# A change to a kernel

A Trainium2 kernel in Tile. Each change is traced through the code before it is run; then its result is given, and at the end why.

## The inputs

From the reference program:

~~~python
D_MODEL = 1024
BATCH = 1
SEQ = 512
DEPTH = 1
DEC_BATCH = 1
DEC_SEQ = 256
PAST_LEN = 128
HEAD_DIM = 64
N_HEADS_A = 8
N_HEADS_B = 4
N_HEADS_TOTAL = N_HEADS_A + N_HEADS_B
DILATED_BRANCHES = ((128, 1), (512, 4), (2048, 16))
A_WIDTH = N_HEADS_A * HEAD_DIM
B_QK_WIDTH = N_HEADS_B * 2 * HEAD_DIM
B_V_WIDTH = N_HEADS_B * 2 * HEAD_DIM
IN_WIDTH = 3 * A_WIDTH + 2 * B_QK_WIDTH + B_V_WIDTH
MIX_WIDTH = A_WIDTH + B_V_WIDTH
NUM_BUCKETS = 32
MAX_DISTANCE = 1024
Q_BLOCK = 128
N_KEYS = 128
N_EXPERTS = N_KEYS * N_KEYS
PEER_HEADS = 8
D_KEY = 256
D_KEY_HALF = D_KEY // 2
PEER_TOPK = 16
TOKEN_CHUNK = 128
NORM_EPS = 1e-6
NEG_INF = -1e30
ATTN_SCALE = HEAD_DIM ** -0.5
kernel_name = 'hymba_dilated_diff_peer_encoder'
_drawn_inputs = setup_inputs
def setup_inputs(seed: int = 0) -> dict:
    key = jax.random.key(seed)
    ks = jax.random.split(key, 20)
    f32 = jnp.float32
    def gain(k, shape):
        return 1.0 + 0.01 * jax.random.normal(k, shape, f32)
    return {
        'x_prompt': jax.random.normal(ks[0], (BATCH, SEQ, D_MODEL), f32),
        'x_sample': jax.random.normal(ks[1], (DEC_BATCH, DEC_SEQ, D_MODEL), f32),
        'rel_bias': 0.1 * jax.random.normal(ks[2], (NUM_BUCKETS, N_HEADS_TOTAL), f32),
        'attn_norm_g': gain(ks[3], (DEPTH, D_MODEL)),
        'w_in': jax.random.normal(ks[4], (DEPTH, D_MODEL, IN_WIDTH), f32) * D_MODEL ** -0.5,
        'q_norm_a': gain(ks[5], (DEPTH, HEAD_DIM)),
        'k_norm_a': gain(ks[6], (DEPTH, HEAD_DIM)),
        'q_norm_b': gain(ks[7], (DEPTH, HEAD_DIM)),
        'k_norm_b': gain(ks[8], (DEPTH, HEAD_DIM)),
        'lambda_q1': 0.1 * jax.random.normal(ks[9], (DEPTH, HEAD_DIM), f32),
        'lambda_k1': 0.1 * jax.random.normal(ks[10], (DEPTH, HEAD_DIM), f32),
        'lambda_q2': 0.1 * jax.random.normal(ks[11], (DEPTH, HEAD_DIM), f32),
        'lambda_k2': 0.1 * jax.random.normal(ks[12], (DEPTH, HEAD_DIM), f32),
        'diff_norm_g': gain(ks[13], (DEPTH, 2 * HEAD_DIM)),
        'w_out': jax.random.normal(ks[14], (DEPTH, MIX_WIDTH, D_MODEL), f32) * MIX_WIDTH ** -0.5,
        'ffn_norm_g': gain(ks[15], (DEPTH, D_MODEL)),
        'peer_w_q': jax.random.normal(ks[16], (DEPTH, D_MODEL, PEER_HEADS * D_KEY), f32) * D_MODEL ** -0.5,
        'peer_sub_keys': jax.random.normal(ks[17], (DEPTH, 2, N_KEYS, D_KEY_HALF), f32) * D_KEY_HALF ** -0.5,
        'peer_u': jax.random.normal(ks[18], (DEPTH, N_EXPERTS, D_MODEL), f32) * D_MODEL ** -0.5,
        'peer_v': jax.random.normal(ks[19], (DEPTH, N_EXPERTS, D_MODEL), f32) * D_MODEL ** -0.5,
    }
def setup_inputs(seed=0):
    import zlib
    import numpy as np
    out = dict(_drawn_inputs(seed))
    spreads = {}
    factors = {'attn_norm_g': 6.214,
     'q_norm_a': 8.0,
     'k_norm_a': 8.0,
     'q_norm_b': 8.0,
     'k_norm_b': 8.0,
     'lambda_q1': 7.3,
     'lambda_k1': 8.0,
     'diff_norm_g': 8.0,
     'ffn_norm_g': 8.0,
     'peer_w_q': 4.334,
     'peer_sub_keys': 4.288,
     'peer_u': 4.779,
     'peer_v': 4.278,
     'lambda_q2': 8.0,
     'lambda_k2': 8.0}
    for name, (base, spread) in spreads.items():
        noise = np.random.default_rng([zlib.crc32(name.encode()), seed]).standard_normal(out[name].shape)
        drawn = base * np.exp(spread * noise) if base else spread * noise
        out[name] = __import__('jax').numpy.asarray(drawn.astype(out[name].dtype))
    for name, factor in factors.items():
        out[name] = (out[name] * factor).astype(out[name].dtype)
    return out
~~~

## The kernel

This version passes the check below.

~~~python
import math
from contextlib import ExitStack
import numpy as np
import concourse.bass as bass
import concourse.tile as tile
from concourse import mybir
from concourse._compat import with_exitstack
F32 = mybir.dt.float32
F32R = mybir.dt.float32r
U32 = mybir.dt.uint32
AF = mybir.ActivationFunctionType
OP = mybir.AluOpType
AX = mybir.AxisListType
PSUM = bass.MemoryType.PSUM
DRAM = bass.MemoryType.DRAM
P = 128
D = 1024
DC = D // P
HD = 64
NHA = 8
NHB = 4
NH = NHA + NHB
TOPK = 16
PH = 8
NK = 128
NPK = PH * TOPK
EPS = 1e-6
SPAN = 512
NREL = 2 * SPAN
LAM0 = 0.8 - 0.6 * math.exp(-0.3 * 0)
SEQS = ((0, 4), (4, 2))
NT = 6
DENSE = 4
@with_exitstack
def tile_kernel(ctx, tc, xs_in, relb, onehot, logm, g1, w_in, gqk, lamv, gdiff, w_out, g2, g2row,
                w_q, skT, uT, uv, out_p, out_s, dbg=None):
    nc = tc.nc
    V, S, G, T = nc.vector, nc.scalar, nc.gpsimd, nc.tensor
    def f(ap):
        return ap.bitcast(F32)
    const = ctx.enter_context(tc.tile_pool(name="const", bufs=1))
    dram = ctx.enter_context(tc.tile_pool(name="dram", bufs=1, space=DRAM))
    def mm3(ps, ah, al, bh, bl, start, stop):
        T.matmul(ps, ah, bh, start=start, stop=False)
        T.matmul(ps, ah, bl, start=False, stop=False)
        T.matmul(ps, al, bh, start=False, stop=stop)
    ident = const.tile([P, P], F32, name="ident")
    G.memset(ident, 0.0)
    G.affine_select(out=ident, in_=ident, compare_op=OP.not_equal, fill=1.0, base=0,
                    pattern=[[-1, P]], channel_multiplier=1)
    iota_r = const.tile([P, P], F32, name="iota_r")
    G.iota(iota_r, pattern=[[1, P]], base=0, channel_multiplier=0, allow_small_or_imprecise_dtypes=True)
    mhalf = const.tile([P, 32], F32, name="mhalf")
    V.memset(mhalf, -0.5)
    g1c = const.tile([P, DC], F32, name="g1c")
    nc.sync.dma_start(g1c, g1)
    g2c = const.tile([P, DC], F32, name="g2c")
    nc.sync.dma_start(g2c, g2)
    gqk_c = const.tile([P, 4], F32, name="gqk_c")
    nc.sync.dma_start(gqk_c, gqk)
    gd_c = const.tile([P, 1], F32, name="gd_c")
    nc.sync.dma_start(gd_c, gdiff)
    V.tensor_scalar(gd_c, gd_c, 1.0 - LAM0, None, op0=OP.mult)
    gq_c = const.tile([P, 2], F32, name="gq_c")
    for m in range(2):
        V.tensor_scalar(gq_c[:, m:m + 1], gqk_c[:, 2 * m:2 * m + 1], HD ** -0.5, None, op0=OP.mult)
    lamc = const.tile([P, 1], F32, name="lamc")
    bias_d = dram.tile([NH, P, NREL], F32, name="bias_d")
    x1_d = [dram.tile([P, D], F32, name=f"x1_d{t}") for t in range(NT)]
    with tc.tile_pool(name="setup", bufs=1) as sp, tc.tile_pool(name="setup_ps", bufs=2, space=PSUM) as pp:
        lv = sp.tile([P, 4, HD], F32, name="lv")
        nc.sync.dma_start(lv, bass.AP(tensor=lamv.tensor, offset=lamv.offset, ap=[[0, P], [HD, 4], [1, HD]]))
        lsum = sp.tile([P, 2], F32, name="lsum")
        lscr = sp.tile([P, 2, HD], F32, name="lscr")
        V.tensor_tensor(lscr[:, 0], lv[:, 0], lv[:, 1], op=OP.mult)
        V.tensor_tensor(lscr[:, 1], lv[:, 2], lv[:, 3], op=OP.mult)
        V.tensor_reduce(lsum, lscr, axis=AX.X, op=OP.add)
        S.activation(lsum, lsum, AF.Exp)
        V.tensor_tensor(lamc, lsum[:, 0:1], lsum[:, 1:2], op=OP.subtract)
        V.tensor_scalar(lamc, lamc, LAM0, None, op0=OP.add)
        rb = sp.tile([32, NH], F32, name="rb")
        nc.sync.dma_start(rb, relb)
        oh = sp.tile([32, NREL], F32, name="oh")
        nc.sync.dma_start(oh, onehot)
        lm = sp.tile([NH, NREL], F32, name="lm")
        nc.sync.dma_start(lm, logm)
        bsum = sp.tile([NH, NREL], F32, name="bsum")
        for m in range(2):
            pb = pp.tile([P, 512], F32, name="pb")
            T.matmul(pb[:NH], rb, oh[:, m * 512:(m + 1) * 512], start=True, stop=True)
            V.tensor_tensor(bsum[:, m * 512:(m + 1) * 512], pb[:NH], lm[:, m * 512:(m + 1) * 512], op=OP.add)
        nc.sync.dma_start(bias_d, bsum[:, None, :].to_broadcast([NH, P, NREL]))
    front = ctx.enter_context(ExitStack())
    ps_mm = front.enter_context(tc.tile_pool(name="ps_mm", bufs=2, space=PSUM))
    ps_o = front.enter_context(tc.tile_pool(name="ps_o", bufs=2, space=PSUM))
    ps_tr = front.enter_context(tc.tile_pool(name="ps_tr", bufs=2, space=PSUM))
    ps_pl = front.enter_context(tc.tile_pool(name="ps_pl", bufs=2, space=PSUM))
    def split(hi, lo, raw, low=None):
        S.copy(hi, raw)
        (low or G).tensor_tensor(lo, raw, f(hi), op=OP.subtract)
    def norm_transpose(xt, gcol, dst_hi, dst_lo, c0, pool, xs_out=None):
        ss = pool.tile([P, 1], F32, name="ss")
        scr = pool.tile([P, D], F32, name="nscr")
        S.activation(scr, xt, AF.Square, accum_out=ss)
        ms = pool.tile([P, 1], F32, name="ms")
        V.tensor_scalar(ms, ss, 1.0 / D, EPS, op0=OP.mult, op1=OP.add)
        rs = pool.tile([P, 1], F32, name="rs")
        G.tensor_tensor(rs, ms, mhalf[:, :1], op=OP.pow)
        xs = xs_out if xs_out is not None else scr
        V.tensor_scalar(xs, xt, rs, None, op0=OP.mult)
        for h in range(2):
            pt = ps_tr.tile([P, 512], F32, name="pt")
            for k in range(4):
                T.transpose(pt[:, k * P:(k + 1) * P], xs[:, (4 * h + k) * P:(4 * h + k + 1) * P], ident)
            for k in range(4):
                d = 4 * h + k
                S.activation(dst_hi[:, d, c0:c0 + P], pt[:, k * P:(k + 1) * P], AF.Copy, scale=gcol[:, d:d + 1])
                V.scalar_tensor_tensor(dst_lo[:, d, c0:c0 + P], pt[:, k * P:(k + 1) * P], gcol[:, d:d + 1],
                                       f(dst_hi[:, d, c0:c0 + P]), op0=OP.mult, op1=OP.subtract)
    seq_of = [(0, t) for t in range(4)] + [(1, t) for t in range(2)]
    at = front.enter_context(ExitStack())
    projp = at.enter_context(tc.tile_pool(name="projp", bufs=1))
    proj = projp.tile([P, NT, 6, 512], F32, name="proj")
    hrs = projp.tile([P, NT, 4, 8], F32, name="hrs")
    xtp = front.enter_context(ExitStack())
    xtpool = xtp.enter_context(tc.tile_pool(name="xtp", bufs=1))
    xT = [[xtpool.tile([P, DC, n * P], F32R, name=f"xT{m}{i}") for i in range(2)]
          for m, (_, n) in enumerate(SEQS)]
    with tc.tile_pool(name="inp", bufs=2) as ip, tc.tile_pool(name="wst", bufs=1) as wp:
        for t in range(NT):
            xt = ip.tile([P, D], F32, name="xt")
            nc.sync.dma_start(xt, xs_in[t * P:(t + 1) * P, :])
            m, tt = seq_of[t]
            norm_transpose(xt, g1c, xT[m][0], xT[m][1], tt * P, ip)
        for nb in range(6):
            wh, wl = [], []
            for hf in range(2):
                raw = wp.tile([P, 4, 512], F32, name="wraw", bufs=2)
                nc.sync.dma_start(raw, w_in[hf * 512:(hf + 1) * 512, nb * 512:(nb + 1) * 512]
                                  .rearrange("(k p) n -> p k n", p=P))
                h_ = wp.tile([P, 4, 512], F32R, name="wh", bufs=3)
                l_ = wp.tile([P, 4, 512], F32R, name="wl", bufs=3)
                for k in range(4):
                    split(h_[:, k], l_[:, k], raw[:, k])
                wh.append(h_)
                wl.append(l_)
            for t in range(NT):
                m, tt = seq_of[t]
                cs = slice(tt * P, (tt + 1) * P)
                ps = ps_mm.tile([P, 512], F32, name="pmm")
                for d in range(DC):
                    mm3(ps, xT[m][0][:, d, cs], xT[m][1][:, d, cs], wh[d // 4][:, d % 4], wl[d // 4][:, d % 4],
                        d == 0, d == DC - 1)
                S.copy(proj[:, t, nb], ps)
                if nb in (2, 5):
                    continue
                qb = nb if nb < 2 else nb - 1
                sq = ip.tile([P, 8, HD], F32, name="sq")
                S.activation(sq.rearrange("p h d -> p (h d)"), ps, AF.Square)
                hs = ip.tile([P, 8], F32, name="hs")
                V.tensor_reduce(hs, sq, axis=AX.X, op=OP.add)
                V.tensor_scalar(hs, hs, 1.0 / HD, EPS, op0=OP.mult, op1=OP.add)
                G.tensor_tensor(hrs[:, t, qb], hs, mhalf[:, :8], op=OP.pow)
    xtp.close()
    mixs = ctx.enter_context(ExitStack())
    mixp = mixs.enter_context(tc.tile_pool(name="mixp", bufs=1, side="right"))
    mixT = [mixp.tile([P, DC, n * P], F32, name=f"mixT{m}") for m, (_, n) in enumerate(SEQS)]
    with tc.tile_pool(name="att", bufs=2) as ap_, tc.tile_pool(name="att1", bufs=1) as ap1:
        def qk_planes(t0, n, blk, col, gq, gk):
            qh = ap_.tile([P, 512], F32R, name="qh", bufs=4)
            kh = ap_.tile([P, 512], F32R, name="kh", bufs=4)
            kl = ap_.tile([P, 512], F32R, name="kl", bufs=4)
            w = n * P
            pq = ps_pl.tile([P, 512], F32, name="pl")
            pk = ps_pl.tile([P, 512], F32, name="pl")
            for pd, b, e in ((pq, blk, V), (pk, blk + 1, G)):
                qb = b if b < 2 else b - 1
                dup = ap_.tile([P, 4, 2, HD], F32, name=f"dup{b % 3}")
                e.tensor_tensor(dup[:, :n], proj[:, t0:t0 + n, b, None, col:col + HD].to_broadcast([P, n, 2, HD]),
                                hrs[:, t0:t0 + n, qb, col // HD, None, None].to_broadcast([P, n, 2, HD]), op=OP.mult)
                for i in range(n):
                    T.transpose(pd[:, i * P:(i + 1) * P], dup[:, i].rearrange("p a d -> p (a d)"), ident)
            S.activation(kh[:, :w], pk[:, :w], AF.Copy, scale=gk)
            V.scalar_tensor_tensor(kl[:, :w], pk[:, :w], gk, f(kh[:, :w]), op0=OP.mult, op1=OP.subtract)
            S.activation(qh[:, :w], pq[:, :w], AF.Copy, scale=gq)
            V.scalar_tensor_tensor(qh[HD:, :w], pq[HD:, :w], gq[HD:], f(qh[HD:, :w]), op0=OP.mult, op1=OP.subtract)
            return qh, kh, kl
        def probs(planes, q, n, toe):
            qh, kh, kl = planes
            w = n * P
            ps = ps_mm.tile([P, 512], F32, name="pmm")
            T.matmul(ps[:, :w], qh[:, q * P:(q + 1) * P], kh[:, :w], start=True, stop=False)
            T.matmul(ps[:, :w], qh[:, q * P:(q + 1) * P], kl[:, :w], start=False, stop=True)
            sc = ap_.tile([P, 512], F32, name="sc", bufs=4)
            mx = ap_.tile([P, 1], F32, name="mx", bufs=8)
            V.tensor_tensor_reduce(sc[:, :w], ps[:, :w], toe[:, 384 - P * q:384 - P * q + w], -1.0, 3.0e38,
                                   OP.add, OP.min, mx)
            pr = ap_.tile([P, 512], F32, name="pr", bufs=4)
            sm = ap_.tile([P, 1], F32, name="sm", bufs=8)
            S.activation(pr[:, :w], sc[:, :w], AF.Exp, bias=mx, scale=-1.0, accum_out=sm)
            rc = ap_.tile([P, 1], F32, name="rc", bufs=8)
            V.reciprocal(rc, sm)
            return pr, rc
        def transpose_probs(pr, q, n):
            pth = ap_.tile([P, 4, P], F32R, name="pth", bufs=4)
            ptl = ap_.tile([P, 4, P], F32R, name="ptl", bufs=4)
            pt = ps_tr.tile([P, 512], F32, name="pt")
            for k in range(n):
                T.transpose(pt[:, k * P:(k + 1) * P], pr[:, k * P:(k + 1) * P], ident)
            ptv = pt[:, :n * P].rearrange("p (k q) -> p k q", q=P)
            S.copy(pth[:, :n], ptv)
            V.tensor_tensor(ptl[:, :n], ptv, f(pth[:, :n]), op=OP.subtract)
            return pth, ptl
        def toeplitz(h):
            toe = ap_.tile([P, 896], F32, name="toe")
            nc.sync.dma_start(toe, bass.AP(tensor=bias_d.tensor, offset=bias_d.offset + h * P * NREL + 127,
                                           ap=[[NREL - 1, P], [1, 896]]))
            return toe
        for m, (t0, n) in enumerate(SEQS):
            w = n * P
            vh = ap1.tile([P, 4, 512], F32R, tag="vh", name="vah")
            vl = ap1.tile([P, 4, 512], F32R, tag="vl", name="val")
            for i in range(n):
                split(vh[:, i], vl[:, i], proj[:, t0 + i, 2])
            for pair in range(4):
                for hh in range(2):
                    h = 2 * pair + hh
                    po = ps_o.tile([P, 512], F32, name="pmm")
                    toe = toeplitz(h)
                    planes = qk_planes(t0, n, 0, h * HD, gq_c[:, 0:1], gqk_c[:, 1:2])
                    for q in range(n):
                        pr, rc = probs(planes, q, n, toe)
                        pn = ap_.tile([P, 512], F32, name="pn", bufs=4)
                        G.tensor_scalar(pn[:, :w], pr[:, :w], rc, 1.0, op0=OP.mult, op1=OP.mult)
                        pth, ptl = transpose_probs(pn, q, n)
                        vc = slice(pair * P, (pair + 1) * P)
                        for k in range(n):
                            mm3(po[:, q * P:(q + 1) * P], vh[:, k, vc], vl[:, k, vc], pth[:, k], ptl[:, k],
                                k == 0, k == n - 1)
                    hs = slice(hh * HD, (hh + 1) * HD)
                    S.copy(mixT[m][hs, pair, :w], po[hs, :w])
            bh = ap1.tile([P, 4, 512], F32R, tag="vh", name="vbh")
            bl = ap1.tile([P, 4, 512], F32R, tag="vl", name="vbl")
            for i in range(n):
                split(bh[:, i], bl[:, i], proj[:, t0 + i, 5])
            for h in range(NHB):
                toe = toeplitz(NHA + h)
                pl1 = qk_planes(t0, n, 3, (2 * h) * HD, gq_c[:, 1:2], gqk_c[:, 3:4])
                pl2 = qk_planes(t0, n, 3, (2 * h + 1) * HD, gq_c[:, 1:2], gqk_c[:, 3:4])
                po = ps_o.tile([P, 512], F32, name="pmm")
                for q in range(n):
                    p1, r1 = probs(pl1, q, n, toe)
                    p2, r2 = probs(pl2, q, n, toe)
                    pn = ap_.tile([P, 512], F32, name="pn", bufs=4)
                    G.tensor_scalar(pn[:, :w], p2[:, :w], r2, lamc, op0=OP.mult, op1=OP.mult)
                    V.scalar_tensor_tensor(pn[:, :w], p1[:, :w], r1, pn[:, :w], op0=OP.mult, op1=OP.subtract)
                    pth, ptl = transpose_probs(pn, q, n)
                    qs = slice(q * P, (q + 1) * P)
                    for k in range(n):
                        mm3(po[:, qs], pth[:, k], ptl[:, k], bh[:, k, h * P:(h + 1) * P],
                            bl[:, k, h * P:(h + 1) * P], k == 0, k == n - 1)
                pov = po[:, :w].rearrange("p (q d) -> p q d", d=P)
                sq = ap_.tile([P, 4, P], F32, name="osq")
                S.activation(sq[:, :n].rearrange("p q d -> p (q d)"), po[:, :w], AF.Square)
                hs = ap_.tile([P, 4], F32, name="ohs")
                V.tensor_reduce(hs[:, :n], sq[:, :n], axis=AX.X, op=OP.add)
                V.tensor_scalar(hs[:, :n], hs[:, :n], 1.0 / P, EPS, op0=OP.mult, op1=OP.add)
                hr = ap_.tile([P, 4], F32, name="ohr")
                G.tensor_tensor(hr[:, :n], hs[:, :n], mhalf[:, :n], op=OP.pow)
                on = ap_.tile([P, 4, P], F32, name="on")
                V.tensor_tensor(on[:, :n], pov, hr[:, :n, None].to_broadcast([P, n, P]), op=OP.mult)
                pt = ps_tr.tile([P, 512], F32, name="pt")
                for q in range(n):
                    T.transpose(pt[:, q * P:(q + 1) * P], on[:, q], ident)
                S.activation(mixT[m][:, 4 + h, :w], pt[:, :w], AF.Copy, scale=gd_c)
    at.close()
    late = ctx.enter_context(tc.tile_pool(name="late", bufs=1, side="left"))
    x2T = [[late.tile([P, DC, n * P], F32R, name=f"x2T{m}{i}") for i in range(2)] for m, (_, n) in enumerate(SEQS)]
    x2 = [late.tile([P, D], F32, name=f"x2_{t}") for t in range(NT)]
    if dbg is not None and "mix" in dbg:
        for m, (t0, n) in enumerate(SEQS):
            nc.sync.dma_start(dbg["mix"][:, :, t0 * P:(t0 + n) * P], mixT[m])
    with tc.tile_pool(name="outp", bufs=2) as op_, tc.tile_pool(name="wo", bufs=1) as wp:
        g2b = op_.tile([P, D], F32, name="g2b", bufs=1)
        nc.sync.dma_start(g2b, bass.AP(tensor=g2row.tensor, offset=g2row.offset, ap=[[0, P], [1, D]]))
        oh_ = wp.tile([P, DC, D], F32R, name="woh")
        ol_ = wp.tile([P, DC, D], F32R, name="wol")
        for d in range(DC):
            raw = op_.tile([P, D], F32, name="woraw")
            nc.sync.dma_start(raw, w_out[d * P:(d + 1) * P, :])
            split(oh_[:, d], ol_[:, d], raw)
        for t in range(NT):
            m, tt = seq_of[t]
            cs = slice(tt * P, (tt + 1) * P)
            xt = op_.tile([P, D], F32, name="xt2", bufs=1)
            nc.sync.dma_start(xt, xs_in[t * P:(t + 1) * P, :])
            x1 = op_.tile([P, D], F32, name="x1")
            mh = op_.tile([P, DC, P], F32R, name="mh", bufs=1)
            ml = op_.tile([P, DC, P], F32R, name="ml", bufs=1)
            split(mh, ml, mixT[m][:, :, cs])
            for h in range(2):
                hs = slice(h * 512, (h + 1) * 512)
                ps = ps_mm.tile([P, 512], F32, name="pmm")
                for d in range(DC):
                    mm3(ps, mh[:, d], ml[:, d], oh_[:, d, hs], ol_[:, d, hs],
                        d == 0, d == DC - 1)
                V.tensor_tensor(x1[:, hs], ps, xt[:, hs], op=OP.add)
            nc.sync.dma_start(x1_d[t], x1)
            norm_transpose(x1, g2c, x2T[m][0], x2T[m][1], tt * P, op_, xs_out=x2[t])
            G.tensor_tensor(x2[t], x2[t], g2b, op=OP.mult)
    if dbg is not None and "x1" in dbg:
        for t in range(NT):
            nc.sync.dma_start(dbg["x1"][t * P:(t + 1) * P], x1_d[t])
    mixs.close()
    eidx = [late.tile([P, NPK], U32, name=f"eidx{t}") for t in range(NT)]
    gate = [late.tile([P, NPK], F32, name=f"gate{t}") for t in range(NT)]
    with tc.tile_pool(name="rt1", bufs=1) as rp1:
      with tc.tile_pool(name="rt", bufs=2) as rp:
        sk = [rp1.tile([P, 2, P], F32R, name=f"sk{i}") for i in range(2)]
        skr = rp1.tile([P, 2, P], F32, name="skr")
        nc.sync.dma_start(skr, skT.rearrange("z k n -> k z n"))
        split(sk[0], sk[1], skr)
        tv = [rp1.tile([P, PH, 2, TOPK], F32, name=f"tv{t}") for t in range(NT)]
        ti = [rp1.tile([P, PH, 2, TOPK], U32, name=f"ti{t}") for t in range(NT)]
        for wb in range(8):
            raw = rp.tile([P, DC, 256], F32, name="wqraw")
            nc.sync.dma_start(raw, w_q[:, wb * 256:(wb + 1) * 256].rearrange("(k p) n -> p k n", p=P))
            qh_ = rp.tile([P, DC, 256], F32R, name="wqh")
            ql_ = rp.tile([P, DC, 256], F32R, name="wql")
            for d in range(0, DC, 2):
                split(qh_[:, d:d + 2], ql_[:, d:d + 2], raw[:, d:d + 2])
            for pz in (2 * wb, 2 * wb + 1):
                p_, z = divmod(pz, 2)
                ws = slice(z * P, (z + 1) * P)
                qT = {}
                for m, (t0, n) in enumerate(SEQS):
                    w = n * P
                    ps = ps_mm.tile([P, 512], F32, name="pmm")
                    for d in range(DC):
                        mm3(ps[:, :w], qh_[:, d, ws], ql_[:, d, ws], x2T[m][0][:, d], x2T[m][1][:, d],
                            d == 0, d == DC - 1)
                    hh = rp.tile([P, 512], F32R, name=f"qTh{m}")
                    ll = rp.tile([P, 512], F32R, name=f"qTl{m}")
                    S.copy(hh[:, :w], ps[:, :w])
                    V.tensor_tensor(ll[:, :w], ps[:, :w], f(hh[:, :w]), op=OP.subtract)
                    pt = ps_tr.tile([P, 512], F32, name="pt")
                    for i in range(n):
                        cs = slice(i * P, (i + 1) * P)
                        mm3(pt[:, cs], hh[:, cs], ll[:, cs], sk[0][:, z], sk[1][:, z], True, True)
                    sc = rp.tile([P, 4, NK], F32, name=f"sc{m}", bufs=4)
                    S.copy(sc[:, :n].rearrange("p t k -> p (t k)"), pt[:, :w])
                    for i in range(n):
                        t = t0 + i
                        a, b = tv[t][:, p_, z, 0:8], tv[t][:, p_, z, 8:16]
                        s2 = rp.tile([P, NK], F32, name="s2", bufs=3)
                        V.max(a, sc[:, i])
                        V.max_index(ti[t][:, p_, z, 0:8], a, sc[:, i])
                        V.match_replace(s2, a, sc[:, i], -3.0e38)
                        V.max(b, s2)
                        V.max_index(ti[t][:, p_, z, 8:16], b, s2)
      with tc.tile_pool(name="rt2", bufs=2) as rp:
        for t in range(NT):
            cand = rp.tile([P, PH, TOPK, TOPK], F32, name="cand")
            G.tensor_tensor(cand, tv[t][:, :, 0, :, None].to_broadcast([P, PH, TOPK, TOPK]),
                            tv[t][:, :, 1, None, :].to_broadcast([P, PH, TOPK, TOPK]), op=OP.add)
            best = rp.tile([P, PH, TOPK], F32, name="best")
            pos = rp.tile([P, PH, TOPK], U32, name="pos")
            for p_ in range(PH):
                cf = cand[:, p_].rearrange("p a b -> p (a b)")
                a, b = best[:, p_, 0:8], best[:, p_, 8:16]
                V.max(a, cf)
                V.max_index(pos[:, p_, 0:8], a, cf)
                c2 = rp.tile([P, 256], F32, name="c2", bufs=3)
                V.match_replace(c2, a, cf, -3.0e38)
                V.max(b, c2)
                V.max_index(pos[:, p_, 8:16], b, c2)
            g_ = gate[t].rearrange("p (a b) -> p a b", b=TOPK)
            V.tensor_tensor(g_, best, best[:, :, 0:1].to_broadcast([P, PH, TOPK]), op=OP.subtract)
            S.activation(gate[t], gate[t], AF.Exp)
            gs = rp.tile([P, PH], F32, name="gs")
            V.tensor_reduce(gs, g_, axis=AX.X, op=OP.add)
            gr = rp.tile([P, PH], F32, name="gr")
            V.reciprocal(gr, gs)
            V.tensor_tensor(g_, g_, gr[:, :, None].to_broadcast([P, PH, TOPK]), op=OP.mult)
            tif = rp.tile([P, PH, 2, TOPK], F32, name="tif")
            V.tensor_copy(tif, ti[t])
            kk = rp.tile([P, 2, PH, TOPK], U32, name="kk")
            V.tensor_scalar(kk[:, 0], pos, 4, None, op0=OP.logical_shift_right)
            V.tensor_scalar(kk[:, 1], pos, 15, None, op0=OP.bitwise_and)
            kf = rp.tile([P, 2, PH, TOPK], F32, name="kf")
            V.tensor_copy(kf, kk)
            ij = rp.tile([P, 2, PH, TOPK], F32, name="ij")
            for z in range(2):
                eq = rp.tile([P, PH, TOPK, TOPK], F32, name="eq")
                V.tensor_tensor(eq, kf[:, z, :, :, None].to_broadcast([P, PH, TOPK, TOPK]),
                                iota_r[:, None, None, :TOPK].to_broadcast([P, PH, TOPK, TOPK]), op=OP.is_equal)
                G.tensor_tensor(eq, eq, tif[:, :, z, None, :].to_broadcast([P, PH, TOPK, TOPK]), op=OP.mult)
                V.tensor_reduce(ij[:, z], eq, axis=AX.X, op=OP.add)
            ef = rp.tile([P, NPK], F32, name="ef")
            V.scalar_tensor_tensor(ef, ij[:, 0].rearrange("p a b -> p (a b)"), float(NK),
                                   ij[:, 1].rearrange("p a b -> p (a b)"), op0=OP.mult, op1=OP.add)
            V.tensor_copy(eidx[t], ef)
    if dbg is not None and "eidx" in dbg:
        for t in range(NT):
            nc.sync.dma_start(dbg["eidx"][t * P:(t + 1) * P], eidx[t])
            nc.sync.dma_start(dbg["gate"][t * P:(t + 1) * P], gate[t])
    front.close()
    with tc.tile_pool(name="ga", bufs=2) as gp:
        for t in range(NT):
            acc = gp.tile([P, D], F32, name="acc")
            nc.sync.dma_start(acc, x1_d[t])
            for b in range(0, NPK, 4):
                rows = []
                h = gp.tile([P, 4], F32, name="h", bufs=4)
                wgt = gp.tile([P, 4], F32, name="wgt", bufs=4)
                for k in range(4):
                    r = gp.tile([P, 2 * D], F32, name="row", bufs=9)
                    G.indirect_dma_start(out=r, out_offset=None, in_=uv,
                                         in_offset=bass.IndirectOffsetOnAxis(ap=eidx[t][:, b + k:b + k + 1], axis=0))
                    scr = gp.tile([P, D], F32, name="gscr")
                    V.tensor_tensor_reduce(scr, r[:, :D], x2[t], 1.0, 0.0, OP.mult, OP.add, h[:, k:k + 1])
                    rows.append(r)
                S.activation(wgt, h, AF.Gelu)
                V.tensor_tensor(wgt, wgt, gate[t][:, b:b + 4], op=OP.mult)
                for k in range(4):
                    V.scalar_tensor_tensor(acc, rows[k][:, D:], wgt[:, k:k + 1], acc, op0=OP.mult, op1=OP.add)
            dst = out_p[t * P:(t + 1) * P] if t < 4 else out_s[(t - 4) * P:(t - 3) * P]
            nc.sync.dma_start(dst, acc)
def _constants():
    rel = np.arange(NREL) - (SPAN - 1)
    n = np.abs(rel)
    nb, me = 16, 8
    large = me + (np.log(np.maximum(n, 1).astype(np.float32) / np.float32(me))
                  / np.float32(math.log(1024 / me)) * np.float32(nb - me)).astype(np.int32)
    large = np.minimum(large, nb - 1)
    bucket = (rel > 0).astype(np.int32) * nb + np.where(n < me, n, large)
    onehot = (bucket[None, :] == np.arange(32)[:, None]).astype(np.float32)
    mult = sum(((rel % d == 0) & (n <= w // 2)).astype(np.int32) for w, d in ((128, 1), (512, 4), (2048, 16)))
    row = np.where(mult > 0, np.log(np.maximum(mult, 1)), -1e30).astype(np.float32)
    logm = np.zeros((NH, NREL), np.float32)
    logm[:NHA] = row
    return onehot, logm
def _layout(inputs):
    a = {k: np.asarray(v) for k, v in inputs.items()}
    onehot, logm = _constants()
    c = np.ascontiguousarray
    return dict(
        xs_in=np.concatenate([a["x_prompt"].reshape(-1, D), a["x_sample"].reshape(-1, D)], 0),
        relb=c(a["rel_bias"]), onehot=onehot, logm=logm,
        g1=c(a["attn_norm_g"].reshape(DC, P).T),
        w_in=c(a["w_in"][0]),
        gqk=c(np.stack([np.concatenate([a[k][0], a[k][0]]) for k in ("q_norm_a", "k_norm_a", "q_norm_b", "k_norm_b")], 1)),
        lamv=c(np.concatenate([a[k] for k in ("lambda_q1", "lambda_k1", "lambda_q2", "lambda_k2")], 0)),
        gdiff=c(a["diff_norm_g"].reshape(P, 1)),
        w_out=c(a["w_out"][0]),
        g2=c(a["ffn_norm_g"].reshape(DC, P).T),
        g2row=c(a["ffn_norm_g"]),
        w_q=c(a["peer_w_q"][0]),
        skT=c(a["peer_sub_keys"][0].transpose(0, 2, 1)),
        uT=c(a["peer_u"][0].reshape(NK, NK, DC, P).transpose(1, 3, 2, 0)),
        uv=np.concatenate([a["peer_u"][0], a["peer_v"][0]], 1),
    )
def kernel(**inputs):
    import concourse.bacc as bacc
    from concourse.bass_utils import run_bass_kernel_spmd
    arrs = _layout(inputs)
    nc = bacc.Bacc("TRN2", target_bir_lowering=False, num_devices=1)
    arrays, args = {}, []
    for name, a in arrs.items():
        arrays[f"in_{name}_dram"] = a
        args.append(nc.dram_tensor(f"in_{name}_dram", a.shape, mybir.dt.from_np(a.dtype), kind="ExternalInput").ap())
    shapes = [(512, D), (256, D)]
    for i, s in enumerate(shapes):
        args.append(nc.dram_tensor(f"out_{i}_dram", s, F32, kind="ExternalOutput").ap())
    with tile.TileContext(nc) as tc:
        tile_kernel(tc, *args)
    r = run_bass_kernel_spmd(nc, [arrays], core_ids=[0])
    return (r.results[0]["out_0_dram"].reshape(1, 512, D), r.results[0]["out_1_dram"].reshape(1, 256, D))
~~~

## The check

Each version is built for the chip and then run in the instruction-level simulator with its race detector on. The run must end, and the outputs must be finite and agree with the reference within bounds. A version can fail by a data race, a semaphore race, a deadlock, NaN or inf, wrong values, a read of memory that it has not written, or a refusal by the build. The simulator fills memory that was never written with NaN and refuses most reads of bytes that still belong to an earlier tile. Tile gives a tile its slot at its first write; tiles of one tag take their slots in the order in which the code first writes them, while other ready work may be reordered; a deadlock over slots is found when the kernel is built.

## Change 1, to the kernel above

~~~diff
--- before.py
+++ after.py
@@ -275,8 +275,14 @@
                 S.activation(mixT[m][:, 4 + h, :w], pt[:, :w], AF.Copy, scale=gd_c)
     at.close()
     late = ctx.enter_context(tc.tile_pool(name="late", bufs=1, side="left"))
-    x2T = [[late.tile([P, DC, n * P], F32R, name=f"x2T{m}{i}") for i in range(2)] for m, (_, n) in enumerate(SEQS)]
-    x2 = [late.tile([P, D], F32, name=f"x2_{t}") for t in range(NT)]
+    x2p = [late.tile([P, DC, 512], F32R, name=f"x2p{i}") for i in range(2)]
+    x2r = {t: late.tile([P, D], F32, name=f"x2r{t}") for t in (4, 5)}
+    eidx = {t: late.tile([P, NPK], U32, name=f"eidx{t}") for t in (4, 5)}
+    gate = {t: late.tile([P, NPK], F32, name=f"gate{t}") for t in (4, 5)}
+    mid = ctx.enter_context(ExitStack())
+    midp = mid.enter_context(tc.tile_pool(name="midp", bufs=1, side="left"))
+    x2s = [midp.tile([P, DC, 256], F32R, name=f"x2s{i}") for i in range(2)]
+    x2T = [x2p, x2s]
     if dbg is not None and "mix" in dbg:
         for m, (t0, n) in enumerate(SEQS):
             nc.sync.dma_start(dbg["mix"][:, :, t0 * P:(t0 + n) * P], mixT[m])
@@ -306,126 +312,218 @@
                         d == 0, d == DC - 1)
                 V.tensor_tensor(x1[:, hs], ps, xt[:, hs], op=OP.add)
             nc.sync.dma_start(x1_d[t], x1)
-            norm_transpose(x1, g2c, x2T[m][0], x2T[m][1], tt * P, op_, xs_out=x2[t])
-            G.tensor_tensor(x2[t], x2[t], g2b, op=OP.mult)
+            norm_transpose(x1, g2c, x2T[m][0], x2T[m][1], tt * P, op_, xs_out=x2r.get(t))
+            if t in x2r:
+                G.tensor_tensor(x2r[t], x2r[t], g2b, op=OP.mult)
     if dbg is not None and "x1" in dbg:
         for t in range(NT):
             nc.sync.dma_start(dbg["x1"][t * P:(t + 1) * P], x1_d[t])
     mixs.close()
-    eidx = [late.tile([P, NPK], U32, name=f"eidx{t}") for t in range(NT)]
-    gate = [late.tile([P, NPK], F32, name=f"gate{t}") for t in range(NT)]
-    with tc.tile_pool(name="rt1", bufs=1) as rp1:
-      with tc.tile_pool(name="rt", bufs=2) as rp:
-        sk = [rp1.tile([P, 2, P], F32R, name=f"sk{i}") for i in range(2)]
-        skr = rp1.tile([P, 2, P], F32, name="skr")
-        nc.sync.dma_start(skr, skT.rearrange("z k n -> k z n"))
-        split(sk[0], sk[1], skr)
-        tv = [rp1.tile([P, PH, 2, TOPK], F32, name=f"tv{t}") for t in range(NT)]
-        ti = [rp1.tile([P, PH, 2, TOPK], U32, name=f"ti{t}") for t in range(NT)]
-        for wb in range(8):
-            raw = rp.tile([P, DC, 256], F32, name="wqraw")
-            nc.sync.dma_start(raw, w_q[:, wb * 256:(wb + 1) * 256].rearrange("(k p) n -> p k n", p=P))
-            qh_ = rp.tile([P, DC, 256], F32R, name="wqh")
-            ql_ = rp.tile([P, DC, 256], F32R, name="wql")
-            for d in range(0, DC, 2):
-                split(qh_[:, d:d + 2], ql_[:, d:d + 2], raw[:, d:d + 2])
-            for pz in (2 * wb, 2 * wb + 1):
-                p_, z = divmod(pz, 2)
-                ws = slice(z * P, (z + 1) * P)
-                qT = {}
-                for m, (t0, n) in enumerate(SEQS):
-                    w = n * P
-                    ps = ps_mm.tile([P, 512], F32, name="pmm")
-                    for d in range(DC):
-                        mm3(ps[:, :w], qh_[:, d, ws], ql_[:, d, ws], x2T[m][0][:, d], x2T[m][1][:, d],
-                            d == 0, d == DC - 1)
-                    hh = rp.tile([P, 512], F32R, name=f"qTh{m}")
-                    ll = rp.tile([P, 512], F32R, name=f"qTl{m}")
-                    S.copy(hh[:, :w], ps[:, :w])
-                    V.tensor_tensor(ll[:, :w], ps[:, :w], f(hh[:, :w]), op=OP.subtract)
-                    pt = ps_tr.tile([P, 512], F32, name="pt")
-                    for i in range(n):
-                        cs = slice(i * P, (i + 1) * P)
-                        mm3(pt[:, cs], hh[:, cs], ll[:, cs], sk[0][:, z], sk[1][:, z], True, True)
-                    sc = rp.tile([P, 4, NK], F32, name=f"sc{m}", bufs=4)
-                    S.copy(sc[:, :n].rearrange("p t k -> p (t k)"), pt[:, :w])
-                    for i in range(n):
-                        t = t0 + i
-                        a, b = tv[t][:, p_, z, 0:8], tv[t][:, p_, z, 8:16]
-                        s2 = rp.tile([P, NK], F32, name="s2", bufs=3)
-                        V.max(a, sc[:, i])
-                        V.max_index(ti[t][:, p_, z, 0:8], a, sc[:, i])
-                        V.match_replace(s2, a, sc[:, i], -3.0e38)
-                        V.max(b, s2)
-                        V.max_index(ti[t][:, p_, z, 8:16], b, s2)
-      with tc.tile_pool(name="rt2", bufs=2) as rp:
-        for t in range(NT):
-            cand = rp.tile([P, PH, TOPK, TOPK], F32, name="cand")
-            G.tensor_tensor(cand, tv[t][:, :, 0, :, None].to_broadcast([P, PH, TOPK, TOPK]),
-                            tv[t][:, :, 1, None, :].to_broadcast([P, PH, TOPK, TOPK]), op=OP.add)
-            best = rp.tile([P, PH, TOPK], F32, name="best")
-            pos = rp.tile([P, PH, TOPK], U32, name="pos")
-            for p_ in range(PH):
-                cf = cand[:, p_].rearrange("p a b -> p (a b)")
-                a, b = best[:, p_, 0:8], best[:, p_, 8:16]
-                V.max(a, cf)
-                V.max_index(pos[:, p_, 0:8], a, cf)
-                c2 = rp.tile([P, 256], F32, name="c2", bufs=3)
-                V.match_replace(c2, a, cf, -3.0e38)
-                V.max(b, c2)
-                V.max_index(pos[:, p_, 8:16], b, c2)
-            g_ = gate[t].rearrange("p (a b) -> p a b", b=TOPK)
-            V.tensor_tensor(g_, best, best[:, :, 0:1].to_broadcast([P, PH, TOPK]), op=OP.subtract)
-            S.activation(gate[t], gate[t], AF.Exp)
-            gs = rp.tile([P, PH], F32, name="gs")
-            V.tensor_reduce(gs, g_, axis=AX.X, op=OP.add)
-            gr = rp.tile([P, PH], F32, name="gr")
-            V.reciprocal(gr, gs)
-            V.tensor_tensor(g_, g_, gr[:, :, None].to_broadcast([P, PH, TOPK]), op=OP.mult)
-            tif = rp.tile([P, PH, 2, TOPK], F32, name="tif")
-            V.tensor_copy(tif, ti[t])
-            kk = rp.tile([P, 2, PH, TOPK], U32, name="kk")
-            V.tensor_scalar(kk[:, 0], pos, 4, None, op0=OP.logical_shift_right)
-            V.tensor_scalar(kk[:, 1], pos, 15, None, op0=OP.bitwise_and)
-            kf = rp.tile([P, 2, PH, TOPK], F32, name="kf")
-            V.tensor_copy(kf, kk)
-            ij = rp.tile([P, 2, PH, TOPK], F32, name="ij")
-            for z in range(2):
-                eq = rp.tile([P, PH, TOPK, TOPK], F32, name="eq")
-                V.tensor_tensor(eq, kf[:, z, :, :, None].to_broadcast([P, PH, TOPK, TOPK]),
-                                iota_r[:, None, None, :TOPK].to_broadcast([P, PH, TOPK, TOPK]), op=OP.is_equal)
-                G.tensor_tensor(eq, eq, tif[:, :, z, None, :].to_broadcast([P, PH, TOPK, TOPK]), op=OP.mult)
-                V.tensor_reduce(ij[:, z], eq, axis=AX.X, op=OP.add)
-            ef = rp.tile([P, NPK], F32, name="ef")
-            V.scalar_tensor_tensor(ef, ij[:, 0].rearrange("p a b -> p (a b)"), float(NK),
-                                   ij[:, 1].rearrange("p a b -> p (a b)"), op0=OP.mult, op1=OP.add)
+    sk = [midp.tile([P, 2, P], F32R, name=f"sk{i}") for i in range(2)]
+    skr = midp.tile([P, 2, P], F32, name="skr")
+    nc.sync.dma_start(skr, skT.rearrange("z k n -> k z n"))
+    split(sk[0], sk[1], skr)
+    tv = [midp.tile([P, PH, 2, TOPK], F32, name=f"tv{t}") for t in range(NT)]
+    ti = [midp.tile([P, PH, 2, TOPK], U32, name=f"ti{t}") for t in range(NT)]
+    rp = mid.enter_context(tc.tile_pool(name="rt", bufs=2))
+    rq = mid.enter_context(tc.tile_pool(name="rt2", bufs=1))
+    def route_keys(m):
+        t0, n = SEQS[m]
+        w = n * P
+        for pz in range(2 * PH):
+            p_, z = divmod(pz, 2)
+            raw = rp.tile([P, DC, P], F32, name="wqraw")
+            nc.sync.dma_start(raw, w_q[:, pz * P:(pz + 1) * P].rearrange("(k p) n -> p k n", p=P))
+            qh_ = rp.tile([P, DC, P], F32R, name="wqh")
+            ql_ = rp.tile([P, DC, P], F32R, name="wql")
+            split(qh_, ql_, raw)
+            ps = ps_mm.tile([P, 512], F32, name="pmm")
+            for d in range(DC):
+                mm3(ps[:, :w], qh_[:, d], ql_[:, d], x2T[m][0][:, d], x2T[m][1][:, d], d == 0, d == DC - 1)
+            hh = rp.tile([P, 512], F32R, name="qTh")
+            ll = rp.tile([P, 512], F32R, name="qTl")
+            S.copy(hh[:, :w], ps[:, :w])
+            V.tensor_tensor(ll[:, :w], ps[:, :w], f(hh[:, :w]), op=OP.subtract)
+            pt = ps_tr.tile([P, 512], F32, name="pt")
+            for i in range(n):
+                cs = slice(i * P, (i + 1) * P)
+                mm3(pt[:, cs], hh[:, cs], ll[:, cs], sk[0][:, z], sk[1][:, z], True, True)
+            sc = rp.tile([P, 4, NK], F32, name="rsc", bufs=4)
+            S.copy(sc[:, :n].rearrange("p t k -> p (t k)"), pt[:, :w])
+            for i in range(n):
+                t = t0 + i
+                a, b = tv[t][:, p_, z, 0:8], tv[t][:, p_, z, 8:16]
+                s2 = rp.tile([P, NK], F32, name="s2")
+                V.max(a, sc[:, i])
+                V.max_index(ti[t][:, p_, z, 0:8], a, sc[:, i])
+                V.match_replace(s2, a, sc[:, i], -3.0e38)
+                V.max(b, s2)
+                V.max_index(ti[t][:, p_, z, 8:16], b, s2)
+    def route_pairs(t, g_out):
+        cand = rq.tile([P, PH, TOPK, TOPK], F32, name="cand")
+        G.tensor_tensor(cand, tv[t][:, :, 0, :, None].to_broadcast([P, PH, TOPK, TOPK]),
+                        tv[t][:, :, 1, None, :].to_broadcast([P, PH, TOPK, TOPK]), op=OP.add)
+        best = rq.tile([P, PH, TOPK], F32, name="best", bufs=2)
+        pos = rq.tile([P, PH, TOPK], U32, name="pos", bufs=2)
+        for p_ in range(PH):
+            cf = cand[:, p_].rearrange("p a b -> p (a b)")
+            a, b = best[:, p_, 0:8], best[:, p_, 8:16]
+            V.max(a, cf)
+            V.max_index(pos[:, p_, 0:8], a, cf)
+            c2 = rq.tile([P, 256], F32, name="c2", bufs=2)
+            V.match_replace(c2, a, cf, -3.0e38)
+            V.max(b, c2)
+            V.max_index(pos[:, p_, 8:16], b, c2)
+        g_ = g_out.rearrange("p (a b) -> p a b", b=TOPK)
+        V.tensor_tensor(g_, best, best[:, :, 0:1].to_broadcast([P, PH, TOPK]), op=OP.subtract)
+        S.activation(g_out, g_out, AF.Exp)
+        gs = rq.tile([P, PH], F32, name="gs", bufs=2)
+        V.tensor_reduce(gs, g_, axis=AX.X, op=OP.add)
+        gr = rq.tile([P, PH], F32, name="gr", bufs=2)
+        V.reciprocal(gr, gs)
+        V.tensor_tensor(g_, g_, gr[:, :, None].to_broadcast([P, PH, TOPK]), op=OP.mult)
+        tif = rq.tile([P, PH, 2, TOPK], F32, name="tif", bufs=2)
+        V.tensor_copy(tif, ti[t])
+        kk = rq.tile([P, 2, PH, TOPK], U32, name="kk", bufs=2)
+        V.tensor_scalar(kk[:, 0], pos, 4, None, op0=OP.logical_shift_right)
+        V.tensor_scalar(kk[:, 1], pos, 15, None, op0=OP.bitwise_and)
+        kf = rq.tile([P, 2, PH, TOPK], F32, name="kf", bufs=2)
+        V.tensor_copy(kf, kk)
+        ij = rq.tile([P, 2, NPK], F32, name="ij", bufs=2)
+        for z in range(2):
+            eq = rq.tile([P, PH, TOPK, TOPK], F32, name="eq", bufs=2)
+            V.tensor_tensor(eq, kf[:, z, :, :, None].to_broadcast([P, PH, TOPK, TOPK]),
+                            iota_r[:, None, None, :TOPK].to_broadcast([P, PH, TOPK, TOPK]), op=OP.is_equal)
+            G.tensor_tensor(eq, eq, tif[:, :, z, None, :].to_broadcast([P, PH, TOPK, TOPK]), op=OP.mult)
+            V.tensor_reduce(ij[:, z].rearrange("p (a b) -> p a b", b=TOPK), eq, axis=AX.X, op=OP.add)
+        return ij
+    TB = 32
+    g_d = dram.tile([DENSE * P // TB, P, NK, TB], F32, name="g_d")
+    route_keys(0)
+    with tc.tile_pool(name="gm", bufs=2) as gm:
+        tsel = gm.tile([P, 3, 512], F32, name="tsel", bufs=1)
+        nsel = gm.tile([P, 512], F32, name="nsel", bufs=1)
+        for t in range(DENSE):
+            gt = gm.tile([P, NPK], F32, name="gt", bufs=1)
+            ij = route_pairs(t, gt)
+            pt = ps_tr.tile([P, 512], F32, name="pt")
+            for k, src in enumerate((ij[:, 0], ij[:, 1], gt)):
+                T.transpose(pt[:, k * P:(k + 1) * P], src, ident)
+            S.copy(tsel[:, :, t * P:(t + 1) * P], pt[:, :3 * P].rearrange("p (k c) -> p k c", c=P))
+            S.activation(nsel[:, t * P:(t + 1) * P], pt[:, :P], AF.Copy, scale=-1.0)
+            for tb in range(P // TB):
+                gb = gm.tile([P, NK, TB], F32, name="gb")
+                for c4 in range(TB // 4):
+                    c0 = t * P + tb * TB + c4 * 4
+                    oi = gm.tile([P, 4, P], F32, name="oi", bufs=3)
+                    oj = gm.tile([P, 4, P], F32, name="oj", bufs=3)
+                    on_act = c4 % 2 == 0
+                    if on_act:
+                        sq = gm.tile([P, 4, P], F32, name="isq", bufs=1)
+                        for c in range(4):
+                            S.activation(sq[:, c], iota_r, AF.Square, bias=nsel[:, c0 + c:c0 + c + 1])
+                        S.activation(oi, sq, AF.Relu, bias=1.0, scale=-1.0)
+                    for c in range(4):
+                        cc = c0 + c
+                        if not on_act:
+                            G.tensor_scalar(oi[:, c], iota_r, tsel[:, 0, cc:cc + 1], 1.0, op0=OP.is_equal, op1=OP.mult)
+                        V.tensor_scalar(oj[:, c], iota_r, tsel[:, 1, cc:cc + 1], tsel[:, 2, cc:cc + 1],
+                                        op0=OP.is_equal, op1=OP.mult)
+                    pg = ps_o.tile([P, 4, P], F32, tag="pmm", name="pg")
+                    for c in range(4):
+                        T.matmul(pg[:, c], oi[:, c], oj[:, c], start=True, stop=True)
+                    S.copy(gb[:, :, c4 * 4:c4 * 4 + 4].rearrange("p j t -> p t j"), pg)
+                nc.sync.dma_start(g_d[t * (P // TB) + tb], gb)
+        route_keys(1)
+        for t in (4, 5):
+            ij = route_pairs(t, gate[t])
+            ef = rq.tile([P, NPK], F32, name="ef", bufs=2)
+            V.scalar_tensor_tensor(ef, ij[:, 0], float(NK), ij[:, 1], op0=OP.mult, op1=OP.add)
             V.tensor_copy(eidx[t], ef)
-    if dbg is not None and "eidx" in dbg:
-        for t in range(NT):
-            nc.sync.dma_start(dbg["eidx"][t * P:(t + 1) * P], eidx[t])
-            nc.sync.dma_start(dbg["gate"][t * P:(t + 1) * P], gate[t])
+    mid.close()
     front.close()
-    with tc.tile_pool(name="ga", bufs=2) as gp:
-        for t in range(NT):
-            acc = gp.tile([P, D], F32, name="acc")
-            nc.sync.dma_start(acc, x1_d[t])
-            for b in range(0, NPK, 4):
-                rows = []
-                h = gp.tile([P, 4], F32, name="h", bufs=4)
-                wgt = gp.tile([P, 4], F32, name="wgt", bufs=4)
-                for k in range(4):
-                    r = gp.tile([P, 2 * D], F32, name="row", bufs=9)
-                    G.indirect_dma_start(out=r, out_offset=None, in_=uv,
-                                         in_offset=bass.IndirectOffsetOnAxis(ap=eidx[t][:, b + k:b + k + 1], axis=0))
-                    scr = gp.tile([P, D], F32, name="gscr")
-                    V.tensor_tensor_reduce(scr, r[:, :D], x2[t], 1.0, 0.0, OP.mult, OP.add, h[:, k:k + 1])
-                    rows.append(r)
-                S.activation(wgt, h, AF.Gelu)
-                V.tensor_tensor(wgt, wgt, gate[t][:, b:b + 4], op=OP.mult)
-                for k in range(4):
-                    V.scalar_tensor_tensor(acc, rows[k][:, D:], wgt[:, k:k + 1], acc, op0=OP.mult, op1=OP.add)
-            dst = out_p[t * P:(t + 1) * P] if t < 4 else out_s[(t - 4) * P:(t - 3) * P]
-            nc.sync.dma_start(dst, acc)
+    JB = 4
+    dp = ctx.enter_context(tc.tile_pool(name="dense", bufs=2))
+    gp = ctx.enter_context(tc.tile_pool(name="gath", bufs=2))
+    ps_u = ctx.enter_context(tc.tile_pool(name="ps_u", bufs=2, space=PSUM))
+    ps_b = ctx.enter_context(tc.tile_pool(name="ps_b", bufs=2, space=PSUM))
+    ps_y = ctx.enter_context(tc.tile_pool(name="ps_y", bufs=1, space=PSUM))
+    py = [ps_y.tile([P, 512], F32, name=f"py{d}") for d in range(4)]
+    yacc = dp.tile([P, 4, 512], F32, name="yacc", bufs=1)
+    vrows = uv.rearrange("(i j) d -> j i d", j=NK)
+    for jb in range(NK // JB):
+        gblk = dp.tile([P, DENSE * P // TB, JB, TB], F32, name="gblk")
+        nc.sync.dma_start(gblk, g_d[:, :, jb * JB:(jb + 1) * JB, :].rearrange("b i j t -> i b j t"))
+        pend = []
+        for jj in range(JB):
+            j = jb * JB + jj
+            ur = dp.tile([P, DC, P], F32, name="ur")
+            nc.sync.dma_start(ur, uT[j])
+            uh = dp.tile([P, DC, P], F32R, name="uh")
+            ul = dp.tile([P, DC, P], F32R, name="ul")
+            split(uh, ul, ur, G)
+            pu = ps_u.tile([P, 512], F32, name="pu")
+            for d in range(DC):
+                mm3(pu, uh[:, d], ul[:, d], x2p[0][:, d], x2p[1][:, d], d == 0, d == DC - 1)
+            ge = dp.tile([P, 512], F32, name="ge")
+            S.activation(ge, pu, AF.Gelu)
+            V.tensor_tensor(ge.rearrange("p (b t) -> p b t", t=TB), ge.rearrange("p (b t) -> p b t", t=TB),
+                            gblk[:, :, jj], op=OP.mult)
+            wh = dp.tile([P, 512], F32R, name="wh", bufs=5)
+            wl = dp.tile([P, 512], F32R, name="wl", bufs=5)
+            split(wh, wl, ge, V)
+            vr = dp.tile([P, D], F32, name="vr")
+            nc.sync.dma_start(vr, vrows[j, :, D:])
+            va = [dp.tile([P, 512], F32R, name=f"va{i}") for i in range(2)]
+            vb = [dp.tile([P, 512], F32R, name=f"vb{i}", bufs=6) for i in range(2)]
+            split(va[0], va[1], vr[:, :512], V)
+            split(vb[0], vb[1], vr[:, 512:], V)
+            for d in range(4):
+                ds_ = slice(d * P, (d + 1) * P)
+                mm3(py[d], va[0][:, ds_], va[1][:, ds_], wh, wl, j == 0, j == NK - 1)
+            pend.append((vb, wh, wl))
+        for d in range(4):
+            ds_ = slice(d * P, (d + 1) * P)
+            pb = ps_b.tile([P, 512], F32, name="pb")
+            for k, (vb, wh, wl) in enumerate(pend):
+                mm3(pb, vb[0][:, ds_], vb[1][:, ds_], wh, wl, k == 0, k == JB - 1)
+            if jb == 0:
+                V.tensor_copy(yacc[:, d], pb)
+            else:
+                V.tensor_tensor(yacc[:, d], pb, yacc[:, d], op=OP.add)
+    for t in (4, 5):
+        acc = gp.tile([P, D], F32, name="acc")
+        nc.sync.dma_start(acc, x1_d[t])
+        for b in range(0, NPK, 2):
+            rows = []
+            h = gp.tile([P, 2], F32, name="h", bufs=4)
+            wgt = gp.tile([P, 2], F32, name="wgt", bufs=4)
+            for k in range(2):
+                r = gp.tile([P, 2 * D], F32, name="row", bufs=4)
+                G.indirect_dma_start(out=r, out_offset=None, in_=uv,
+                                     in_offset=bass.IndirectOffsetOnAxis(ap=eidx[t][:, b + k:b + k + 1], axis=0))
+                scr = gp.tile([P, D], F32, name="gscr", bufs=1)
+                V.tensor_tensor_reduce(scr, r[:, :D], x2r[t], 1.0, 0.0, OP.mult, OP.add, h[:, k:k + 1])
+                rows.append(r)
+            S.activation(wgt, h, AF.Gelu)
+            V.tensor_tensor(wgt, wgt, gate[t][:, b:b + 2], op=OP.mult)
+            for k in range(2):
+                V.scalar_tensor_tensor(acc, rows[k][:, D:], wgt[:, k:k + 1], acc, op0=OP.mult, op1=OP.add)
+        nc.sync.dma_start(out_s[(t - 4) * P:(t - 3) * P], acc)
+    for d in range(4):
+        ysb = dp.tile([P, 512], F32, name="ge")
+        S.copy(ysb, py[d])
+        py[d] = ysb
+    yT = [py[d] for d in range(4)] + [yacc[:, d] for d in range(4)]
+    for t in range(DENSE):
+        x1 = gp.tile([P, D], F32, name="acc")
+        nc.sync.dma_start(x1, x1_d[t])
+        for h in range(2):
+            pt = ps_u.tile([P, 512], F32, name="pu")
+            for k in range(4):
+                T.transpose(pt[:, k * P:(k + 1) * P], yT[4 * h + k][:, t * P:(t + 1) * P], ident)
+            V.tensor_tensor(x1[:, h * 512:(h + 1) * 512], pt, x1[:, h * 512:(h + 1) * 512], op=OP.add)
+        nc.sync.dma_start(out_p[t * P:(t + 1) * P], x1)
 def _constants():
     rel = np.arange(NREL) - (SPAN - 1)
     n = np.abs(rel)
@@ -472,7 +570,7 @@
     shapes = [(512, D), (256, D)]
     for i, s in enumerate(shapes):
         args.append(nc.dram_tensor(f"out_{i}_dram", s, F32, kind="ExternalOutput").ap())
-    with tile.TileContext(nc) as tc:
+    with tile.TileContext(nc, schedule_with_timeline_sim=True) as tc:
         tile_kernel(tc, *args)
     r = run_bass_kernel_spmd(nc, [arrays], core_ids=[0])
     return (r.results[0]["out_0_dram"].reshape(1, 512, D), r.results[0]["out_1_dram"].reshape(1, 256, D))
~~~

### Trace

1. The diff in order.
- `late`: `x2p` (2 tiles), `x2r`, `eidx` and `gate` for t=4,5 only. A new left pool `midp` holds `x2s`, `sk`, `skr`, `tv`, `ti`.
- Output phase: `xs_out=x2r.get(t)`; the g2 multiply runs only for t=4,5.
- `route_keys(m)`: one 128-column block of `w_q` per step, pools `rt` (bufs 2), `ps_mm`, `ps_tr`.
- `route_pairs(t, g_out)`: pool `rt2`, returns `ij`.
- `gm` block: one-hot matmuls into `ps_o` tag "pmm", then `gb`, then DRAM `g_d` [16, P, 128, 32].
- Dense block: pools `dense`, `gath`, `ps_u`, `ps_b`, `ps_y`; 32 blocks of 4 j.
- Gather for t=4,5 with `row` bufs=4.
- Final block: `ysb` copies of `py`, transposes, `out_p`.
- `schedule_with_timeline_sim=True`.

2. Space in the routing phase, in bytes per partition. const: 512+512+128+six tiles of 32 = 1344. late: 32768+8192+1024+1024 = 43008. midp: 16384+2048+1024+6144+6144 = 31744. rt: 8192+16384+8192+8192+1024 = 41984. rt2: cand 8192, best and pos 2048, c2 2048, gs and gr 128, tif, kk, kf, ij 8192, eq 16384, ef 1024 = 38016. gm: 6144+2048+512+32768+6144+6144+2048 = 55808. Sum 211904. The Trainium skill's SBUF page gives 224 KiB minus 16 KiB of scratch, so about 212,800 remains and about 900 bytes are left. It fits, narrowly.

3. Space in the other two phases. Output phase: 1344+43008+31744+24576 (mixT)+41152 (outp)+65536 = 207360, below the limit; late plus midp (74752) is smaller than the old late (79872). Dense phase: 1344+43008, dense 16384+8192+16384+4096+20480+8192+8192+24576+8192 = 114688, gath 8192+256+32768+4096 = 45312; total 204352. It fits.

4. PSUM banks. The four front pools take 2 each, 8 in all. `front.close()` comes before `ps_u` (2), `ps_b` (2), `ps_y` (4 names, bufs 1), again 8. The `pg` tile carries `tag="pmm"`, so `ps_o` keeps its two banks.

5. Are the routing operands written before they are read? With t=0, `xs_out` is None, so `xs` is `scr`, rewritten by `V.tensor_scalar(xs, xt, rs, ...)` before the transposes. `x2p` columns 0..511 are filled by t=0..3, `x2s` columns 0..255 by t=4,5. `route_keys(0)` writes all 16 (p_, z) cells of `tv[0..3]` and `ti[0..3]`; `route_keys(1)` those of 4 and 5 before `route_pairs(4)`. For m=1 only `sc[:, :2]` is written and only i=0,1 read. All named bytes have a writer.

6. One-hot build. For even c4, `oi` = relu(1-(iota-i)^2), which is 1 at i and 0 at every other integer; `nsel` holds -i. For odd c4, G compares directly and reads only SBUF. `oj` carries the gate. The matmul contracts over the pick index, giving G[i, j] for each token. `gb` is [i, j, token]; the four-token slices for c4=0..7 cover TB=32. The first `g_d` index is t*4+tb, 0..15, and `gblk` reads "b i j t -> i b j t", matching `[:, :, jj]` viewed against 512 = 16*32 tokens. Duplicate experts add up, as in the gather.

7. Dense loop slots. `wh` and `wl` have bufs=5 and `pend` holds 4 per block; `vb` has bufs=6, 4 held. The fifth `wh` of the next block has a free slot, and the `pb` matmuls that release the first four depend on nothing later. `py[d]` accumulates over j=0..127 with start at j==0, each in its own bank. `yacc` is written by `tensor_copy` at jb=0, then added. uT[j] is [k-partition, DC, i], so pu is [i, token]. This part closes.

8. Gather for t=4,5: `row` has bufs=4 and 2 rows per group; the previous group's rows are freed by its `scalar_tensor_tensor`. `acc` has two slots, each released by its store to `out_s`. Nothing sticks.

9. The final block:
`ysb = dp.tile([P, 512], F32, name="ge")`
`S.copy(ysb, py[d])`
`py[d] = ysb`
`dp` was opened with `bufs=2` and this call gives no `bufs`. Four tiles d=0..3 are made. Does each need its own slot at the same time? Whether the tag is "ge" or the variable's name, it has two slots. The earlier `ge` tiles are dead after `split(wh, wl, ge, V)` at j=127, so they do not matter. Trip d=0 takes slot 0, d=1 slot 1. Trip d=2 must wait for `ysb0` or `ysb1` to be released, which needs all of that tile's readers done.

10. The readers of `ysb0`: `yT[4 * h + k]` with h=0, k=0, at every t in 0..3, so its last reader is the transpose of t=3. That transpose writes a `pt` of tag "pu" in `ps_u`, two slots. Can it run before `ysb2` exists? `pt` of (t=0, h=0) takes its k=0 and k=1 transposes, then needs k=2, which reads `ysb2`. Its slot is released only after the `V.tensor_tensor` that reads the whole `pt`, and that waits for k=2 and k=3.

11. Could reordering of ready work break it? The h=1 tiles read only `yacc` and can finish, freeing their slot. Then `pt` of (t=1, h=0) takes the other slot and stops at its own k=2 as well. Both `ps_u` slots are now held by unfinished tiles, so (t=2, h=0) and (t=3, h=0) can never be first written. `x1`, tag "acc" with two slots, also stays held for t=0 and t=1. `ysb0` and `ysb1` therefore keep readers outstanding, `ysb2` gets no slot, and the transposes that would free everything wait on `ysb2`. The cycle has no exit on any schedule.

12. Could `ysb2` fall back to the PSUM tile? No: `py[d] = ysb` makes `yT` read only the SBUF copies, and the copy of d=2 itself is the instruction without a slot.

13. Weighing. The space sums fit, with the routing phase thin at about 900 bytes; the data paths trace correctly. The slot cycle of four simultaneously live `ge` tiles in two slots is certain and is found when the kernel is built, before any value is computed. The forecast is a deadlock at build; a refusal for space is the only rival and the sums speak against it.

Verdict before the run: it deadlocks (chance of passing: 3 in 100).

### Result

The version deadlocked.

~~~text
DeadlockException: Deadlock detected!
Tile acc_22333 (needed by I-22334, InstDMACopy from kernel.py::520) is waiting for a slot of tag 'acc' (without tag= or offset=, a tile's tag is its name) of pool 'gath' (bufs=2); all of that tag's slots are held by acc_22303, acc_22318.
Tile ge_22299 (needed by I-22300, InstTensorCopy from kernel.py::515) is waiting for a slot of tag 'ge' (without tag= or offset=, a tile's tag is its name) of pool 'dense' (bufs=2); all of that tag's slots are held by ge_22295, ge_22297.
Tile pu_22326 (needed by I-22327, InstMatmult from kernel.py::524) is waiting for a slot of tag 'pu' (without tag= or offset=, a tile's tag is its name) of pool 'ps_u' (bufs=2); all of that tag's slots are held by pu_22305, pu_22320.
If the tiles on a line above must be live at the same time, raise bufs= for their tag or give some of them another tag.
  line 573, in kernel: with tile.TileContext(nc, schedule_with_timeline_sim=True) as tc:
~~~

## Trying a fix

Steps 9 to 11 found this: ge_22295 and ge_22297 are the copies for d=0 and 1, ge_22299 is d=2's, the pu_ and acc_ lines are the transposes and `x1` stalled behind it. Four slots are needed; raising `ge` costs 4096 bytes, new names with `bufs=1` 8192.

~~~diff
--- before.py
+++ after.py
@@ -466,5 +466,5 @@
             for d in range(DC):
                 mm3(pu, uh[:, d], ul[:, d], x2p[0][:, d], x2p[1][:, d], d == 0, d == DC - 1)
-            ge = dp.tile([P, 512], F32, name="ge")
+            ge = dp.tile([P, 512], F32, name="ge", bufs=4)
             S.activation(ge, pu, AF.Gelu)
             V.tensor_tensor(ge.rearrange("p (b t) -> p b t", t=TB), ge.rearrange("p (b t) -> p b t", t=TB),
@@ -512,5 +512,5 @@
         nc.sync.dma_start(out_s[(t - 4) * P:(t - 3) * P], acc)
     for d in range(4):
-        ysb = dp.tile([P, 512], F32, name="ge")
+        ysb = dp.tile([P, 512], F32, name="ge", bufs=4)
         S.copy(ysb, py[d])
         py[d] = ysb
~~~

With four slots, all four `ysb` copies can be live, so every `pt` finishes, `pu` and `acc` rotate, and the stores to `out_p` follow. Both calls state the same count. The dense phase grows from 204352 to 208448 bytes of about 212,800, leaving about 4,400. The remaining risk is a fault that the deadlock hid: the routing phase with about 900 bytes spare, or values in the new dense path. The traced data paths make a pass likely. Chance of passing: 82 in 100.

The patched version passed the check.

The patched version passed, so four slots end the cycle and the build fits; it was not run on a chip. The `bufs=4` on the loop's own `ge` line was not tested without the other. The patch cures the fault and adds no order: the copies stay separate tiles, and the price is the 4096 bytes. The risks that the forecast named did not show.

## Why change 1 failed

The rule, from the message and from Tile's giving a tile its slot at its first write: tiles of one tag that must be live together must not outnumber its slots, or the next first write waits for a release that depends on it. The kernel before the change held no such set: it added each group into `acc`, and its `rows` kept four `row` tiles of nine slots.

On a chip. The build stops while the instructions are being ordered, so no program exists and nothing reaches a chip.

The trace in hindsight. The verdict was right. Steps 9 to 11 decided it; the `acc` line of the message is a consequence of the same cycle.

Two wordings are false. Step 7, "The fifth `wh` of the next block has a free slot": `JB = 4`, so a block has four; the tile meant is the next block's first. Step 11, "The h=1 tiles read only `yacc` and can finish": only that of t=0 can; pu_22326, likely t=1 with h=1, has no slot.

The space sums recount correctly: 211904, 207360 and 204352 against about 212,800. The message names no space fault; the patched version raises only the last sum, to 208448.

To carry over. When a change allocates tiles in a loop and keeps them in a list for later readers, compare the number live at once with `bufs` of their tag, which defaults to the name, then check whether the last reader of the first tile needs a later one.
